# Query/key L2-norm sums of squares moved to split float32r matmuls, with paired norm steps and a second PSUM bank pair

A Trainium2 kernel in raw Bass, reviewed for correctness before it was run.

## The reference

~~~python
import math
import jax
import jax.numpy as jnp
from jax import lax
import numpy as np
D_MODEL = 2048
BATCH = 1
SEQ = 256
DEPTH = 2
CHUNK = 64
GDN_HEADS = 8
GDN_HEAD_DIM = 128
GDN_WIDTH = GDN_HEADS * GDN_HEAD_DIM
GDN_CONV = 4
CONV_WIDTH = 1024
CONV_KERNEL = 31
ATT_HEADS = 8
ATT_KV_HEADS = 2
ATT_HEAD_DIM = 128
ATT_WIDTH = ATT_HEADS * ATT_HEAD_DIM
ATT_KV_WIDTH = ATT_KV_HEADS * ATT_HEAD_DIM
IDX_HEADS = 8
IDX_HEAD_DIM = 64
TOPK_MAX = 256
QBLOCK = 128
REL_BUCKETS = 32
REL_MAX_DIST = 128
N_BRANCH = 3
EPS = 1e-6
IN_SPLITS = (3 * GDN_WIDTH, GDN_WIDTH, GDN_HEADS, GDN_HEADS, 2 * CONV_WIDTH, CONV_WIDTH,
             ATT_WIDTH, ATT_KV_WIDTH, ATT_KV_WIDTH, ATT_WIDTH, IDX_HEADS * IDX_HEAD_DIM,
             IDX_HEAD_DIM, IDX_HEADS, N_BRANCH * D_MODEL)
N_IN = sum(IN_SPLITS)
kernel_name = 'hybrid_gdn_conformer_dsa_trunk'
def rms_norm(x, g):
    xf = x.astype(jnp.float32)
    y = xf * lax.rsqrt(jnp.mean(xf * xf, axis=-1, keepdims=True) + EPS)
    return (y * g.astype(jnp.float32)).astype(x.dtype)
def layer_norm(x, g, b):
    xf = x.astype(jnp.float32)
    mu = jnp.mean(xf, axis=-1, keepdims=True)
    var = jnp.mean(jnp.square(xf - mu), axis=-1, keepdims=True)
    y = (xf - mu) * lax.rsqrt(var + EPS)
    return (y * g.astype(jnp.float32) + b.astype(jnp.float32)).astype(x.dtype)
def l2_norm(x):
    xf = x.astype(jnp.float32)
    return xf * lax.rsqrt(jnp.sum(xf * xf, axis=-1, keepdims=True) + EPS)
def causal_depthwise_conv(x, w):
    k = w.shape[0]
    return lax.conv_general_dilated(
        x, w[:, None, :].astype(x.dtype), window_strides=(1,), padding=[(k - 1, 0)],
        dimension_numbers=('NWC', 'WIO', 'NWC'), feature_group_count=x.shape[-1])
def split_columns(p):
    outs = []
    start = 0
    for size in IN_SPLITS:
        outs.append(p[..., start:start + size])
        start += size
    return outs
def t5_bucket(rel):
    nb = REL_BUCKETS // 2
    max_exact = nb // 2
    offset = jnp.where(rel > 0, nb, 0)
    n = jnp.abs(rel)
    nf = jnp.maximum(n, 1).astype(jnp.float32)
    large = max_exact + (jnp.log(nf / max_exact) / math.log(REL_MAX_DIST / max_exact)
                         * (nb - max_exact)).astype(jnp.int32)
    large = jnp.minimum(large, nb - 1)
    return offset + jnp.where(n < max_exact, n, large)
def gated_delta_rule(q, k, v, g, beta):
    bsz, seq, nh, dk = q.shape
    dv = v.shape[-1]
    nc = seq // CHUNK
    f32 = jnp.float32
    def chunks(t):
        return t.astype(f32).reshape(bsz, nc, CHUNK, nh, -1).transpose(0, 1, 3, 2, 4)
    qc = chunks(q) * (dk ** -0.5)
    kc = chunks(k)
    vc = chunks(v)
    gc = jnp.cumsum(chunks(g[..., None])[..., 0], axis=-1)
    bc = chunks(beta[..., None])
    pos = jnp.arange(CHUNK)
    incl = pos[:, None] >= pos[None, :]
    strict = pos[:, None] > pos[None, :]
    decay = jnp.exp(jnp.where(incl, gc[..., :, None] - gc[..., None, :], -jnp.inf))
    kb = kc * bc
    a_strict = jnp.where(strict, jnp.einsum('bnhid,bnhjd->bnhij', kb, kc) * decay, 0.0)
    eye = jnp.eye(CHUNK, dtype=f32)
    t_inv = lax.linalg.triangular_solve(eye + a_strict, jnp.broadcast_to(eye, a_strict.shape),
                                        left_side=True, lower=True)
    u = t_inv @ (vc * bc)
    w = t_inv @ (kb * jnp.exp(gc)[..., None])
    intra = jnp.where(incl, jnp.einsum('bnhid,bnhjd->bnhij', qc, kc) * decay, 0.0)
    def step(state, inp):
        q_i, k_i, u_i, w_i, g_i, a_i = inp
        v_new = u_i - w_i @ state
        o_i = (q_i * jnp.exp(g_i)[..., None]) @ state + a_i @ v_new
        g_last = g_i[..., -1]
        k_dec = k_i * jnp.exp(g_last[..., None] - g_i)[..., None]
        state = state * jnp.exp(g_last)[..., None, None] + jnp.einsum('bhcd,bhce->bhde', k_dec, v_new)
        return state, o_i
    xs = tuple(jnp.moveaxis(t, 1, 0) for t in (qc, kc, u, w, gc, intra))
    s0 = jnp.zeros((bsz, nh, dk, dv), f32)
    _, o = lax.scan(step, s0, xs)
    return o.transpose(1, 0, 3, 2, 4).reshape(bsz, seq, nh, dv).astype(v.dtype)
def dsa_sparse_attention(q, k, v, q_idx, k_idx, w_idx, rel_bias):
    bsz, seq = q.shape[:2]
    topk = min(TOPK_MAX, seq // 4)
    nblk = seq // QBLOCK
    grp = ATT_HEADS // ATT_KV_HEADS
    key_pos = jnp.arange(seq)
    f32 = jnp.float32
    k_idx_f = k_idx.astype(f32)
    def block(i):
        start = i * QBLOCK
        qb = lax.dynamic_slice_in_dim(q, start, QBLOCK, axis=1)
        qib = lax.dynamic_slice_in_dim(q_idx, start, QBLOCK, axis=1).astype(f32)
        wib = lax.dynamic_slice_in_dim(w_idx, start, QBLOCK, axis=1).astype(f32)
        qpos = start + jnp.arange(QBLOCK)
        s_idx = jnp.einsum('bqhd,bsd->bqhs', qib, k_idx_f) * (IDX_HEAD_DIM ** -0.5)
        score = jnp.einsum('bqh,bqhs->bqs', wib * (IDX_HEADS ** -0.5), jax.nn.relu(s_idx))
        admissible = (key_pos[None, :] // CHUNK) <= (qpos[:, None] // CHUNK)
        score = jnp.where(admissible[None], score, -jnp.inf)
        _, sel = lax.top_k(score, topk)
        valid = (sel // CHUNK) <= (qpos[None, :, None] // CHUNK)
        kg = jax.vmap(lambda kk, ii: kk[ii])(k, sel).astype(f32)
        vg = jax.vmap(lambda vv, ii: vv[ii])(v, sel).astype(f32)
        qg = qb.reshape(bsz, QBLOCK, ATT_KV_HEADS, grp, ATT_HEAD_DIM).astype(f32)
        logits = jnp.einsum('bqhgd,bqnhd->bqhgn', qg, kg) * (ATT_HEAD_DIM ** -0.5)
        bias = rel_bias[t5_bucket(sel - qpos[None, :, None])].astype(f32)
        bias = bias.reshape(bsz, QBLOCK, topk, ATT_KV_HEADS, grp).transpose(0, 1, 3, 4, 2)
        logits = jnp.where(valid[:, :, None, None, :], logits + bias, -jnp.inf)
        p = jax.nn.softmax(logits, axis=-1)
        o = jnp.einsum('bqhgn,bqnhd->bqhgd', p, vg)
        return o.reshape(bsz, QBLOCK, ATT_WIDTH).astype(q.dtype)
    out = lax.map(block, jnp.arange(nblk))
    return out.transpose(1, 0, 2, 3).reshape(bsz, seq, ATT_WIDTH)
def setup_inputs(seed: int = 0) -> dict:
    key = jax.random.key(seed)
    ks = jax.random.split(key, 24)
    d = D_MODEL
    def nrm(k, shape, scale):
        return jax.random.normal(k, shape, jnp.float32) * scale
    return {
        'x': nrm(ks[0], (BATCH, SEQ, d), 1.0),
        'c': nrm(ks[1], (BATCH, d), 1.0),
        'rel_bias': nrm(ks[2], (REL_BUCKETS, ATT_HEADS), 0.5),
        'w_ada': nrm(ks[3], (DEPTH, d, 3 * d), 0.5 * d ** -0.5),
        'b_ada': nrm(ks[4], (DEPTH, 3 * d), 0.02),
        'norm_g': 1.0 + nrm(ks[5], (DEPTH, d), 0.02),
        'w_in': nrm(ks[6], (DEPTH, d, N_IN), d ** -0.5),
        'b_gate': nrm(ks[7], (DEPTH, N_BRANCH * d), 0.02),
        'conv_a_w': nrm(ks[8], (DEPTH, GDN_CONV, 3 * GDN_WIDTH), GDN_CONV ** -0.5),
        'a_log': jnp.log(jax.random.uniform(ks[9], (DEPTH, GDN_HEADS), jnp.float32, 1.0, 16.0)),
        'dt_bias': -4.0 + nrm(ks[10], (DEPTH, GDN_HEADS), 0.5),
        'gdn_norm_g': 1.0 + nrm(ks[11], (DEPTH, GDN_HEAD_DIM), 0.02),
        'w_proj_a': nrm(ks[12], (DEPTH, GDN_WIDTH, d), GDN_WIDTH ** -0.5),
        'conv_b_w': nrm(ks[13], (DEPTH, CONV_KERNEL, CONV_WIDTH), CONV_KERNEL ** -0.5),
        'conv_b_b': nrm(ks[14], (DEPTH, CONV_WIDTH), 0.02),
        'ln_b_g': 1.0 + nrm(ks[15], (DEPTH, CONV_WIDTH), 0.02),
        'ln_b_b': nrm(ks[16], (DEPTH, CONV_WIDTH), 0.02),
        'w_proj_b': nrm(ks[17], (DEPTH, CONV_WIDTH, d), CONV_WIDTH ** -0.5),
        'q_norm_g': 1.0 + nrm(ks[18], (DEPTH, ATT_HEAD_DIM), 0.02),
        'k_norm_g': 1.0 + nrm(ks[19], (DEPTH, ATT_HEAD_DIM), 0.02),
        'w_proj_c': nrm(ks[20], (DEPTH, ATT_WIDTH, d), ATT_WIDTH ** -0.5),
        'w_out': nrm(ks[21], (DEPTH, d, d), d ** -0.5),
    }
def reference(x, c, rel_bias, w_ada, b_ada, norm_g, w_in, b_gate, conv_a_w, a_log, dt_bias,
              gdn_norm_g, w_proj_a, conv_b_w, conv_b_b, ln_b_g, ln_b_b, w_proj_b, q_norm_g,
              k_norm_g, w_proj_c, w_out):
    bsz, seq, _ = x.shape
    f32 = jnp.float32
    cond = jax.nn.silu(c)
    for layer in range(DEPTH):
        shift, scale, gate = jnp.split((cond @ w_ada[layer] + b_ada[layer])[:, None, :], 3, axis=-1)
        h = rms_norm(x, norm_g[layer]) * (1.0 + scale) + shift
        (qkv_a, z_a, beta_raw, alpha_raw, glu_in, z_b, q_c, k_c, v_c, z_c,
         q_i, k_i, w_i, gate_raw) = split_columns(h @ w_in[layer])
        qkv_a = jax.nn.silu(causal_depthwise_conv(qkv_a, conv_a_w[layer]))
        q_a, k_a, v_a = (t.reshape(bsz, seq, GDN_HEADS, GDN_HEAD_DIM) for t in jnp.split(qkv_a, 3, axis=-1))
        beta = jax.nn.sigmoid(beta_raw.astype(f32))
        g = -jnp.exp(a_log[layer].astype(f32)) * jax.nn.softplus(alpha_raw.astype(f32) + dt_bias[layer])
        o_a = gated_delta_rule(l2_norm(q_a), l2_norm(k_a), v_a, g, beta)
        y_a = rms_norm(o_a, gdn_norm_g[layer]).reshape(bsz, seq, GDN_WIDTH) * jax.nn.silu(z_a)
        a_half, b_half = jnp.split(glu_in, 2, axis=-1)
        u = causal_depthwise_conv(a_half * jax.nn.sigmoid(b_half), conv_b_w[layer]) + conv_b_b[layer]
        y_b = jax.nn.silu(layer_norm(u, ln_b_g[layer], ln_b_b[layer])) * jax.nn.silu(z_b)
        q_c = rms_norm(q_c.reshape(bsz, seq, ATT_HEADS, ATT_HEAD_DIM), q_norm_g[layer])
        k_c = rms_norm(k_c.reshape(bsz, seq, ATT_KV_HEADS, ATT_HEAD_DIM), k_norm_g[layer])
        v_c = v_c.reshape(bsz, seq, ATT_KV_HEADS, ATT_HEAD_DIM)
        o_c = dsa_sparse_attention(q_c, k_c, v_c, q_i.reshape(bsz, seq, IDX_HEADS, IDX_HEAD_DIM),
                                   k_i, w_i, rel_bias)
        y_c = o_c * jax.nn.silu(z_c)
        g_a, g_b, g_c = jnp.split(jax.nn.sigmoid(gate_raw + b_gate[layer]), 3, axis=-1)
        merged = (g_a * (y_a @ w_proj_a[layer]) + g_b * (y_b @ w_proj_b[layer])
                  + g_c * (y_c @ w_proj_c[layer]))
        x = x + gate * (merged @ w_out[layer])
    return x
_drawn_inputs = setup_inputs
def setup_inputs(seed=0):
    import zlib
    import numpy as np
    out = dict(_drawn_inputs(seed))
    spreads = {}
    factors = {'rel_bias': 4.21,
     'b_ada': 3.475,
     'norm_g': 7.317,
     'b_gate': 8.0,
     'gdn_norm_g': 8.0,
     'conv_b_b': 8.0,
     'ln_b_g': 8.0,
     'ln_b_b': 8.0,
     'q_norm_g': 8.0,
     'k_norm_g': 8.0}
    for name, (base, spread) in spreads.items():
        noise = np.random.default_rng([zlib.crc32(name.encode()), seed]).standard_normal(out[name].shape)
        drawn = base * np.exp(spread * noise) if base else spread * noise
        out[name] = jnp.asarray(drawn.astype(out[name].dtype))
    for name, factor in factors.items():
        out[name] = (out[name] * factor).astype(out[name].dtype)
    return out
~~~

## The kernel before

This version passed the check below.

Parts that the change does not touch are left out, as marked.

~~~python
from contextlib import ExitStack
import math
import numpy as np
import concourse.bass as bass
from concourse import mybir
F32 = mybir.dt.float32
F32R = mybir.dt.float32r
ALU = mybir.AluOpType
ACT = mybir.ActivationFunctionType
AX = mybir.AxisListType
P = 128
D = 2048
T = 256
DEPTH = 2
KT = D // P
HEADS = 8
CHUNK = 64
NCH = T // CHUNK
TT = T // P
TAPS_A = 4
TAPS_B = 31
CW = 1024
CT = CW // P
KVH = 2
IH, IDIM = 8, 64
TOPK = 64
BUCKETS = 32
EPS = 1e-6
NEG = -3.0e38
TAKEN = -3.39e38
COL = {}
# ... lines 32 to 37 left out
N_IN = _at
MISC = IDIM + 3 * HEADS
MH = IDIM
HK = 2
GW = 512
HC = P * HK * GW
RING = 4
SPLITS = 4 * RING
STAGES = 8
G_IN = KT // HK
G_PR = CT // HK
GROUPS = 2 + 1 + 1 + 4 + 6 + 2 + 2 + 2 + 12 + 12 + 4
HCL = 36 * G_IN + 12 * G_PR
GATE = {"a": 0, "b": 1, "c": 2}
PIECE = {}
# ... lines 53 to 60 left out
PAR = {}
# ... lines 62 to 67 left out
NP = _at
BASE = 16
LEVELS = 2
CON = {}
# ... lines 72 to 76 left out
NCONST = _at
# ... lines 78 to 116 left out
def trunk(nc, xt, cvec, rel_bias, w_ada, w_first, w_piece, w_misc, b_gate, params, consts, hot, out):
    ctx = ExitStack()
    with ctx:
# ... lines 120 to 155 left out
        rbt = tiny("rbt", [HEADS])
        epsb = tiny("epsb", [3])
        rq = tiny("rq", [HEADS * TT])
        modr = tiny("modr", [D // 32])
# ... lines 160 to 166 left out
        yl = sb("yl", 122, [CT, T], F32R)
        qkv = sb("qkv", 130, [24, T])
        qg, kdec, uu = qkv[:, 0:8, :], qkv[:, 8:16, :], qkv[:, 16:24, :]
        aT = sb("aT", 154, [HEADS, TT, CHUNK])
        pad = TAPS_B - 1
# ... lines 172 to 178 left out
        qi = sb("qi", 114, [4, T])
        bias = sb("bias", 118, [3 * HEADS * P])
        sqk = sb("sqk", 146, [10, T])
        probs = sb("probs", 154, [HEADS, T])
        rl = sb("rl", 162, [HEADS, T])
        pt = sb("pt", 162, [TT, HEADS, P])
        oc = sb("oc", 170, [CT, T])
        mraw = sb("mraw", 187, [KT, MISC])
        mh = sb("mh", 187, [KT, MISC], F32R, KT * MISC * 4)
        ml = sb("ml", 187, [KT, MISC], F32R, 2 * KT * MISC * 4)
        mrow = sb("mrow", 205, [T])
        glt = sb("glt", 162, [4, T])
        glt1 = sb("glt1", 166, [4, T])
        cacc = sb("cacc", 192, [4, T])
        ctan = sb("ctan", 196, [4, T])
        zs = [sb("zs0", 187, [CT, T]), sb("zs1", 195, [CT, T])]
        zt = sb("zt", 203, [4, T])
        zsc = sb("zsc", 98, [CT, T])
        ztc = sb("ztc", 118, [4, T])
        nsq = [sb("nsq0", 195, [4, T]), sb("nsq1", 199, [4, T])]
        kn = sb("kn", 187, [2, T])
        vs = sb("vs", 191, [2, T])
        vb = sb("vb", 193, [2, TT, P])
        kbg = sb("kbg", 195, [2, TT, P])
        nn = sb("nn", 197, [4, CHUNK])
        tm = sb("tm", 199, [4, CHUNK])
        um = sb("um", 201, [4, CHUNK])
        xm = sb("xm", 189, [4, CHUNK])
        dec = sb("dec", 190, [4, CHUNK])
        gb = sb("gb", 205, [4, P])
        dd = sb("dd", 199, [4, CHUNK])
        rows = sb("rows", 174, [BASE, 4, BASE])
        step = sb("step", 178, [4, BASE])
        egr = sb("egr", 203, [4, P])
        state = sb("state", 187, [HEADS, P])
        vnew = [sb("vnew0", 191, [HEADS, P]), sb("vnew1", 94, [HEADS, P])]
        wq = sb("wq", 162, [HEADS, NCH - 1, P])
        otok = [sb("otok0", 174, [HEADS, P]), kdec[:, :, 0:P]]
        lst = sb("lst", 132, [2, T])
        lnt = sb("lnt", 122, [CT, T])
        lss = sb("lss", 130, [2, T])
        xs = sb("xs", 130, [KT, T])
        adaw = [sb(f"adaw{n}", at, [2, 2, GW]) for n, at in enumerate((154, 162, 187, 195))]
        modw = [sb("modw0", 146, [D]), sb("modw1", 162, [D])]
        acc = sb("acc", 170, [2, D])
# ... lines 224 to 228 left out
        ps = nc.alloc_psum_tensor("ps", [P, 8, 512], F32)
        pb = [ps[:, 4 + n, :] for n in range(4)]
        rstp = ps[:, 5, T:2 * T]
        skew = nc.dram_tensor("skew", (HEADS, P, 2 * T), F32, kind="Internal").ap()
        x1 = nc.dram_tensor("x1", (P, KT * T), F32, kind="Internal").ap()
        sems = {}
        def sem(name):
            if name not in sems:
                sems[name] = ctx.enter_context(nc.semaphore(name))
            return sems[name]
        def c_(name, at=0, n=None):
            o, s = CON[name]
            return con[:, o + at:o + at + (n or s)]
        ident, ones = c_("ident"), c_("ones")
        def p_(layer, name, at=0, n=None):
            o, s = PAR[name]
# ... lines 245 to 251 left out
        SHIFT, SCALE, GATING = 0, 1, 2
        def merged_ps(q):
            return ps[:, MERGED_B[q]:MERGED_B[q] + 2, :].rearrange("p b (c t) -> p (b c) t", t=T)
        TURN = G_IN + G_PR
        UNIT_A, UNIT_S = 4, 3
        UNIT_W = (UNIT_A, 7, 11, KT - 1, KT)
        ADA_SIDE = 2
        NORM = (2, 0, 1, 3)
        SCALE_AT = {(0, 4): 4, (0, 6): 5, (0, 7): 6, (1, 1): 7, (1, 3): 8, (1, 5): 9, (1, 7): 10,
# ... lines 261 to 264 left out
        def turn_units(layer, br, last):
            if br == "b":
                part = (layer, GATING, UNIT_A) if not last else (layer + 1, SHIFT, 0)
            elif br == "a":
                part = (layer + 1, SHIFT, UNIT_A) if not last else (layer + 1, SCALE, 0)
            return part if br != "c" and part[0] < DEPTH else None
        CONV_EARLY, CONV_MISC = 23, 16
        GATING_T, SHIFT_T, SCALE_T, TILES_T, MERGED_T = 4, 8, 11, 15, 4
        MERGED_B = (0, 4, 6, 2)
        PREP_K, PREP_QK = 1, 6
        INV_X = [18, 21]
        INV_Y = [19, 22]
        HALF = CHUNK // 2
        CHUNKS = (slice(0, CHUNK), slice(CHUNK, 2 * CHUNK))
        def halves(ap, level, upper):
            w = BASE << level
            if len(ap.shape) == 2:
                return ap.rearrange("p (g u s) -> p g u s", u=2, s=w)[:, :, upper, :]
            return ap.rearrange("p m (g u s) -> p m g u s", u=2, s=w)[:, :, :, upper, :]
        block = ctx.enter_context(nc.Block())
        @block.sync
        def _(sp):
            sp.dma_start(craw[:], cvec).then_inc(sem("c_landed"), 16)
            sp.dma_start(con[:, 0:2 * P], consts[:, 0:2 * P]).then_inc(sem("con_landed"), 16)
            sp.dma_start(hotsb[0:BUCKETS, :], hot).then_inc(sem("hot_landed"), 16)
            sp.dma_start(rbt[0:BUCKETS, :], rel_bias).then_inc(sem("rb_landed"), 16)
            def masks_load():
                sp.dma_start(con[:, 2 * P:], consts[:, 2 * P:]).then_inc(sem("masks_landed"), 16)
            def ada_load(n):
                q, j = n // 8, n % 8
                if n >= 4:
                    sp.wait_ge(sem("ada_used"), n - 3)
                sp.dma_start(adaw[j % 4][:], w_first[n]).then_inc(ada_landed[j % 4], 16)
                if n == 2:
                    sp.dma_start(xs[:], xt.rearrange("p (k t) -> p k t", t=T)).then_inc(sem("x_landed"), 16)
                    sp.dma_start(par[:], params).then_inc(sem("par_landed"), 16)
            def store(layer):
                dst = out if layer == DEPTH - 1 else x1
# ... lines 303 to 308 left out
            for layer in range(DEPTH):
# ... lines 310 to 315 left out
                def group(name, g, hc, n=G_IN, units=()):
                    for j in range(n):
                        stream(name, g, j, hc + j, j % RING)
                        if j in units:
                            units[j]()
                def mod_load(l, part, kt, u, s):
                    sp.wait_ge(sem("mod_used"), u + 1)
                    sp.dma_start(modw[s][:], w_ada[l, bass.ds(kt * P, P), part * D:(part + 1) * D]
                                 ).then_inc(mod_landed[s], 16)
                hc = h0
# ... lines 326 to 434 left out
        def _(act):
            A = nc.scalar
# ... lines 437 to 472 left out
            for layer in range(DEPTH):
# ... lines 474 to 523 left out
                for n, dst in enumerate((qk[:, 0:4], qk[:, 4:8], None, qi[:])):
# ... lines 525 to 532 left out
                    if n < 2:
                        A.activation(sqk[:, 4 * n:4 * n + 4], pairv(n), ACT.Square)
                        A.activation(dst, pairv(n), ACT.Copy, scale=p_(layer, "q_g")).then_inc(gemm_free[n], 1)
                    elif n == 2:
                        kpart = ps[:, 0, :].rearrange("p (c t) -> p c t", t=T)
                        A.activation(sqk[:, 8:10], kpart, ACT.Square).then_inc(sem("sqk_ready"), 1)
                        A.copy(qk[:, 8:10], kpart)
                        A.copy(vt[:], ps[:, 1, :].rearrange("p (c t) -> p c t", t=T)).then_inc(gemm_free[0], 1)
# ... lines 541 to 548 left out
                A.activation(sqk[:, 8:10], pb[3].rearrange("p (c t) -> p c t", t=T), ACT.Sqrt,
                             bias=epsb[:, 0:1], scale=1.0 / P)
                A.activation(rq[:], pb[2][:, 0:HEADS * TT], ACT.Sqrt, bias=epsb[:, 2:3]).then_inc(sem("qk_rms"), 1)
                act.wait_ge(sem("tok_ready"), L1)
                tanh_half(gt2[:], tok[:, :, HEADS:2 * HEADS]).then_inc(sem("beta_tanh"), 1)
                act.wait_ge(sem("soft_in"), L1)
                A.activation(gt1[:], gt1[:], ACT.Exp, scale=-1.0)
                A.activation(ea[:], p_(layer, "a_log"), ACT.Exp)
                A.drain()
                A.activation(gt1[:], gt1[:], ACT.Ln, bias=1.0).then_inc(sem("soft_out"), 1)
                def attend_relu(qb):
                    keys = P * (qb + 1)
# ... lines 561 to 566 left out
                def attend_exp(qb, h0=0, h1=HEADS):
                    keys = P * (qb + 1)
                    act.wait_ge(sem("max_ready"), 2 * layer + qb + 1)
                    for h in range(h0, h1):
                        last = A.activation(probs[:, h, 0:keys], probs[:, h, 0:keys], ACT.Exp, bias=mx[:, h:h + 1],
                                            accum_out=ssum[:, h:h + 1])
                    if h1 == HEADS:
                        last.then_inc(sem("exp_ready"), 1)
                    if qb == 0:
                        act.wait_ge(sem("gc_ready"), L1)
                        A.activation(beg[:], gc[:, 0], ACT.Exp)
                        A.activation(kde[:], kde[:], ACT.Exp).then_inc(sem("dec_exp"), 1)
                def attend_pt(qb):
                    act.wait_ge(sem("pt_done"), 2 * layer + qb + 1)
                    for kt in range(qb + 1):
                        last = A.copy(pt[:, kt, :, :],
                                      ps[:, 4 + 2 * kt:6 + 2 * kt, :].rearrange("p b (c t) -> p (b c) t", t=P))
                    last.then_inc(sem("pt_ready"), 1)
                def attend_out(qb):
                    act.wait_ge(sem("pv_done"), 2 * layer + qb + 1)
                    A.copy(oc[:, :, qb * P:(qb + 1) * P], ps[:, 4:6, :].rearrange("p b (c t) -> p (b c) t", t=P)
                           ).then_inc(sem("oc_ready"), 1)
                def norm_sq(n):
                    act.wait_ge(sem("silu_done"), L1)
                    if n >= 2:
                        act.wait_ge(sem("normed"), 4 * layer + n - 1)
                    at = 4 * NORM[n]
                    A.activation(nsq[n % 2][:], qkv[:, at:at + 4], ACT.Square).then_inc(sem("nsq_ready"), 1)
                def norm_rs(n):
                    act.wait_ge(sem("norm_ss"), 4 * layer + n + 1)
                    A.activation(nsq[n % 2][:], ps[:, 6:8, :].rearrange("p b (c t) -> p (b c) t", t=T), ACT.Ln,
                                 bias=epsb[:, 1:2])
                    A.drain()
                    A.activation(nsq[n % 2][:], nsq[n % 2][:], ACT.Exp, scale=-0.5).then_inc(sem("nrs_ready"), 1)
                def yc_high(half):
                    act.wait_ge(sem("yc_ready"), 2 * layer + half + 1)
                    part = slice(4 * half, 4 * half + 4)
                    A.copy(yh[:, part], oc[:, part]).then_inc(sem("yc_high"), 1)
                steps = [attend_relu, attend_exp, attend_pt, attend_out]
                for n in range(8):
                    if n < 5:
                        rounds(hc, RING)
                        steps[n % 4](n // 4)
                        rounds(hc + RING, RING)
                    elif n == 6:
                        rounds(hc, 1)
                        attend_exp(1, 0, 4)
                        rounds(hc + 1, 1, 1)
                        attend_exp(1, 4, HEADS)
                        rounds(hc + 2, 3, 2)
                        attend_pt(1)
                        rounds(hc + 5, 3, 1)
                    elif n == 5:
                        rounds(hc, G_IN)
                        act.wait_ge(sem("conv_a"), 6 * layer + n)
                        tanh_half(ctan[:], cacc[:]).then_inc(sem("conv_a_tanh"), 1)
                    else:
                        norm_sq(0)
                        norm_sq(1)
                        rounds(hc, 1)
                        attend_out(1)
                        norm_rs(0)
                        rounds(hc + 1, 2, 1)
                        norm_sq(2)
                        norm_rs(1)
                        rounds(hc + 3, 2, 3)
                        yc_high(0)
                        norm_sq(3)
                        norm_rs(2)
                        rounds(hc + 5, 2, 1)
                        norm_rs(3)
                        rounds(hc + 7, 1, 3)
                    hc += 2 * RING
                    if 1 <= n <= 6 and n != 5:
                        act.wait_ge(sem("conv_a"), 6 * layer + n)
                        tanh_half(ctan[:], cacc[:]).then_inc(sem("conv_a_tanh"), 1)
                    if n >= 6:
                        act.wait_ge(sem("w_used"), hc)
                        act.wait_ge(sem("zt_free"), 6 * layer + n - 5)
                        tanh_half(ztc[:], pairv(n % 2)).then_inc(sem("zt_ready"), 1)
                yc_high(1)
                def gate_tanh(i, n):
                    act.wait_ge(sem("gate_sum"), i + (n + 1))
                    act.wait_ge(sem("gate_free"), i + (n + 1))
                    tanh_half(gate[:], ps[:, 0:2, :]).then_inc(sem("gate_ready"), 1)
                    act.wait_ge(sem("gate_ready"), i + (n + 1))
                    act.sem_inc(gemm_free[0], 1)
                with act.Fori(0, 4) as i:
                    n1 = i + (4 * layer + 1)
                    at = i * TURN + hc
                    rounds(at, 1)
                    act.wait_ge(sem("prep_d"), n1)
                    A.activation(nn[:], nn[:], ACT.Exp, scale=-1.0)
                    A.activation(dec[:], dec[:], ACT.Exp)
                    A.activation(egr[:], pb[0].rearrange("p (c t) -> p c t", t=P), ACT.Exp
                                 ).then_inc(sem("prep_exp"), 1)
                    rounds(at + 1, G_IN, 1)
# ... lines 664 to 690 left out
                act.wait_ge(sem("ln_var"), L1)
                A.activation(lst[:, 1], pb[3][:, T:2 * T], ACT.Sqrt, bias=epsb[:, 0:1], scale=1.0 / CW
                             ).then_inc(sem("ln_rms"), 1)
                rounds(hc + 10, 1, 2)
# ... lines 695 to 704 left out
                act.wait_ge(sem("o_ss"), L1)
                A.activation(orms[:], oss[:], ACT.Sqrt, bias=epsb[:, 1:2], scale=4.0 / P).then_inc(sem("o_rms"), 1)
                rounds(hc + 1, 3, 1)
                act.wait_ge(sem("ln_out"), L1)
# ... lines 709 to 770 left out
        def _(pe):
            M = nc.tensor
# ... lines 773 to 843 left out
            def ada_sum(q):
# ... lines 845 to 849 left out
                mm.then_inc(sem("ada_turned"), 1)
            def mod_sum(part, n):
                pe.wait_ge(sem("mod_turned"), n)
                by_quadrant = modr[:].rearrange("p (j q) -> p q j", q=4)
# ... lines 854 to 857 left out
            H = (ah, al)
            Y = (yh, yl)
            for layer in range(DEPTH):
# ... lines 861 to 902 left out
                def qk_sums():
                    pe.wait_ge(sem("ub_ready"), L1)
                    pe.wait_ge(sem("sqk_ready"), L1)
                    for h in range(HEADS):
                        for tt in range(TT):
                            M.matmul(pb[2][:, h * TT + tt:h * TT + tt + 1], sqk[:, h, tt * P:(tt + 1) * P],
                                     ones[:, 0:1], start=True, stop=True)
                    M.matmul(pb[3], ones, sqk[:, 8:10].rearrange("p c t -> p (c t)"), start=True, stop=True
                             ).then_inc(sem("qk_ss"), 1)
                def index_scores(qb):
# ... lines 913 to 918 left out
                    else:
                        pe.wait_ge(sem("oc_ready"), 2 * layer + 1)
                    for h in range(IH):
                        r = slice(64 * (h % 2), 64 * (h % 2) + 64)
# ... lines 923 to 925 left out
                def logits(qb):
# ... lines 927 to 929 left out
                    if qb == 0:
                        pe.wait_ge(sem("g_ready"), L1)
                        pe.wait_ge(sem("masks_landed"), 16)
                        for n, m in enumerate(("tri", "blk")):
                            M.matmul(pb[0][:, P + n * 16:P + n * 16 + 16], c_(m),
                                     gdec[:].rearrange("p a h -> p (a h)"), start=True, stop=True)
# ... lines 936 to 941 left out
                    pe.wait_ge(sem("probs_ready"), 2 * layer + qb + 1)
                    if qb == 0:
                        pe.wait_ge(sem("gc_ready"), L1)
                    for kt in range(qb + 1):
                        for h in range(HEADS):
                            mm = M.transpose(ps[:, 4 + 2 * kt + h // 4, (h % 4) * P:(h % 4 + 1) * P],
                                             probs[:, h, kt * P:(kt + 1) * P], ident)
                    mm.then_inc(sem("pt_done"), 1)
                def values(qb):
                    pe.wait_ge(sem("pt_ready"), 2 * layer + qb + 1)
                    for kv in range(KVH):
                        for kt in range(qb + 1):
                            mm = M.matmul(ps[:, 4 + kv, :], vt[:, kt, kv * P:(kv + 1) * P],
                                          pt[:, kt, 4 * kv:4 * kv + 4, :].rearrange("p h t -> p (h t)"),
                                          start=kt == 0, stop=kt == qb)
                    mm.then_inc(sem("pv_done"), 1)
                steps = [index_scores, logits, turn_probs, values]
                def norm_sums(n):
                    pe.wait_ge(sem("nsq_ready"), 4 * layer + n + 1)
                    if n:
                        pe.wait_ge(sem("nrs_ready"), 4 * layer + n)
                    for b in range(2):
                        mm = M.matmul(pb[2 + b], ones, nsq[n % 2][:, 2 * b:2 * b + 2].rearrange("p c t -> p (c t)"),
                                      start=True, stop=True)
                    mm.then_inc(sem("norm_ss"), 1)
                inside = {0: {1: [turn_misc, qk_sums], 4: [lambda: index_scores(0)]}, 2: {4: [lambda: turn_probs(0)]},
                          6: {10: [lambda: turn_probs(1)]},
                          7: {4 * m + 2: [lambda m=m: norm_sums(m)] for m in range(4)}}
                for n in range(8):
                    if n not in (0, 2, 6):
                        steps[n % 4](n // 4)
                    group(n % 2, H, before=inside.get(n))
                with pe.Fori(0, 4) as i:
                    n1 = i + (4 * layer + 1)
                    def block4(o, f):
                        for a in range(2):
                            for tt in range(TT):
                                m = 2 * a + tt
                                mm = f(o[:, m * P:(m + 1) * P], a, slice(tt * P, (tt + 1) * P), m)
                        return mm
                    def by_chunk(f):
                        for a in range(2):
                            for tt in range(TT):
                                for r in CHUNKS:
                                    mm = f(a, 2 * a + tt, r, slice(tt * P + r.start, tt * P + r.stop))
                        return mm
                    def prep_k():
                        pe.wait_ge(sem("prep_in"), n1)
                        block4(pb[0], lambda o, a, t, m: M.matmul(o, gb[:, m], c_("tri"), start=True, stop=True)
                               ).then_inc(sem("prep_rows"), 1)
                        pe.wait_ge(sem("nrs_ready"), 4 * L1)
                        pe.wait_ge(sem("prep_wT"), n1)
                        block4(pb[3], lambda o, a, t, m: M.transpose(o, vs[:, a, t], ident))
                        block4(pb[2], lambda o, a, t, m: M.transpose(o, kn[:, a, t], ident)
                               ).then_inc(sem("prep_kv"), 1)
                        pe.wait_ge(sem("uu_taken"), n1)
                        by_chunk(lambda a, m, r, tr: M.matmul(pb[1][r, m * CHUNK:(m + 1) * CHUNK], kn[:, a, tr],
                                                              kn[:, a, tr], start=True, stop=True)
                                 ).then_inc(sem("prep_gram"), 1)
                    def prep_qk():
                        pe.wait_ge(sem("prep_kvs"), n1)
                        block4(pb[2], lambda o, a, t, m: M.matmul(
                            o, kn[:, a, t], qkv[:, bass.ds(i * 2 + a, 1), t].rearrange("p a t -> p (a t)"),
                            start=True, stop=True)).then_inc(sem("prep_s"), 1)
                    def inv_x(lv):
# ... lines 1007 to 1053 left out
                def ln_sum():
                    pe.wait_ge(sem("inv_u"), (LEVELS + 1) * 4 * L1)
                    pe.wait_ge(sem("prep_wT"), 4 * L1 + 1)
                    pe.wait_ge(sem("ln_tiles"), L1)
                    M.matmul(pb[3][:, 0:T], ones, lss[:, 0], start=True, stop=True).then_inc(sem("ln_sum"), 1)
                def ln_var():
                    pe.wait_ge(sem("ln_sq"), L1)
                    M.matmul(pb[3][:, T:2 * T], ones, lss[:, 1], start=True, stop=True).then_inc(sem("ln_var"), 1)
                def scan_w(c):
                    pe.wait_ge(sem("scan_s"), 3 * layer + c)
# ... lines 1064 to 1085 left out
                def turn_o():
# ... lines 1087 to 1091 left out
                    mm.then_inc(sem("o_turned"), 1)
                group(0, H, before={1: [ln_sum], 2: [lambda: scan_o(0)], 6: [lambda: scan_w(1)],
                                    9: [lambda: scan_o(1)], 13: [lambda: scan_w(2)]})
                group(1, H, before={0: [lambda: scan_o(2)], 4: [lambda: scan_w(3), ln_var],
                                    7: [lambda: scan_o(3)]})
                group(0, H, before={8: [turn_o]})
                group(1, H)
# ... lines 1099 to 1108 left out
                def turn_merged(q):
# ... lines 1110 to 1119 left out
                    mm.then_inc(sem("merged_turned"), 1)
                gate_turns(3, 0, 1, before={GATING_T: [lambda: mod_sum(GATING, 3 * layer + 1)]})
                gate_turns(3, 1, 2)
                gate_turns(3, 3, 1, before={SHIFT_T: [lambda: mod_sum(SHIFT, 3 * layer + 2)]} if layer < DEPTH - 1 else None,
                           before_proj={2 * q + 2: [lambda q=q: turn_merged(q)] for q in range(3)})
                hc += 4 * TURN
                gn = [gn[0] + 4, gn[1] + 4]
                group(0, H, quarter=("merged_split", 4 * layer, 2),
                      before={MERGED_T: [lambda: turn_merged(3)]})
                group(1, H)
                group(0, H)
                steps = None
                if layer < DEPTH - 1:
                    steps = {SCALE_T: [lambda: mod_sum(SCALE, 3 * L1)]}
                    steps[TILES_T] = [lambda: sum_tiles(L1)]
                group(1, H, before=steps)
                if layer < DEPTH - 1:
                    for half in range(2):
                        sum_squares(L1, 3, half)
                assert hc == L1 * HCL
        @block.vector
        def _(dve):
            V = nc.vector
            def done(s):
                V.drain().then_inc(sem(s), 1)
            def pairv(pair):
                return ps[:, 2 * pair:2 * pair + 2, :].rearrange("p b (c t) -> p (b c) t", t=T)
            V.memset(epsb[:, 0:1], EPS)
            V.memset(epsb[:, 1:2], 4 * EPS)
            V.memset(epsb[:, 2:3], P * EPS)
            done("eps_ready")
            for n in range(2):
                dve.sem_inc(sem("mod_used"), 1)
            for name in ("glt_free", "gate_free", "zt_free", "gbias_free", "uu_taken"):
                dve.sem_inc(sem(name), 1)
            dve.wait_ge(sem("cond_tanh"), 1)
            V.scalar_tensor_tensor(cond[:], cond[:], 1.0, craw[:], ALU.add, ALU.mult)
            V.drain()
            V.tensor_scalar(cond[:], cond[:], 0.5, None, ALU.mult)
            def normed_x():
                dve.wait_ge(sem("rms_ready"), 1)
                V.reciprocal(rst[:], rst[:])
                V.drain()
            def normed_quarter(q):
                V.tensor_tensor(merged[:, 4 * q:4 * q + 4], xs[:, 4 * q:4 * q + 4],
                                spread(rst[:], 1, [P, 4, T]), ALU.mult)
# ... lines 1166 to 1185 left out
            def mod_unit(kt, u, s, which, last=KT - 1, first=UNIT_A):
# ... lines 1187 to 1198 left out
                if kt == KT - 1:
# ... lines 1200 to 1202 left out
                    V.tensor_reduce(modr[:], ps[:, 4:8, :].rearrange("p b (n j) -> p (b n) j", j=32), AX.X, ALU.add
                                    ).then_inc(sem("mod_turned"), 1)
            def mods_from(layer, part):
                dst = gout[:] if part == GATING else mods[:, part * KT:(part + 1) * KT]
                return V.tensor_tensor(dst, pb[0][:, part * KT:(part + 1) * KT],
# ... lines 1208 to 1230 left out
            for layer in range(DEPTH):
# ... lines 1232 to 1314 left out
                dve.wait_ge(sem("mh_ready"), L1)
                V.tensor_tensor(ml[:], mraw[:], mh[:].bitcast(F32), ALU.subtract).then_inc(sem("misc_split"), 1)
                conv_b(1, CONV_MISC, TAPS_B)
                conv_b_out(1)
# ... lines 1319 to 1390 left out
                def cumulated():
                    V.tensor_copy(gc[:], pb[0][:, P:P + 32].rearrange("p (n a h) -> p n a h", n=2, a=TT))
                    V.drain()
                    V.tensor_tensor(kde[:], gc[:, 1], gc[:, 0], ALU.subtract).then_inc(sem("gc_ready"), 1)
                def conv_a(i):
                    dve.wait_ge(sem("w_used"), hc + (i + 1) * G_IN)
# ... lines 1397 to 1457 left out
                def prep_inputs(i):
                    V.tensor_copy(gb[:].rearrange("p (a c) t -> p a c t", a=2),
                                  spread(gdec[:, :, bass.ds(i * 2, 2)].rearrange("p c a -> p a c"), 3, [P, 2, TT, P]))
                    V.tensor_copy(kn[:], qkv[:, bass.ds(i * 2 + 8, 2), :])
                    V.tensor_copy(vs[:], qkv[:, bass.ds(i * 2 + 16, 2), :]).then_inc(sem("prep_in"), 1)
                def prep_turn(i):
                    n1 = i + (4 * layer + 1)
# ... lines 1465 to 1506 left out
                    for k in range(BASE - 1, 0, -1):
                        V.tensor_tensor(step[:, :, 0:k], rows[:, k, :, 0:k],
                                        td[:, :, k:k + 1].broadcast_to([P, 4, k]), ALU.mult)
                        V.drain()
                        V.tensor_tensor(td[:, :, 0:k], td[:, :, 0:k], step[:, :, 0:k], ALU.subtract)
                        V.drain()
                    V.tensor_tensor(tc.rearrange("p m (u s) -> p m u s", u=2), spread(td, 2, [P, 4, 2, BASE]),
# ... lines 1514 to 1527 left out
                    V.tensor_copy(elast[:, bass.ds(i * 2, 2), :],
                                  egr[:].rearrange("p (a c) (x t) -> p a (c x) t", a=2, t=CHUNK)[:, :, :, CHUNK - 1])
                    q = qkv[:, 2 * i:2 * i + 2, :].rearrange("p a (c t) -> p a c t", t=CHUNK)
                    e = egr[:].rearrange("p (a c) (u t) -> p a (c u) t", a=2, u=2)
                    V.tensor_tensor(wq[:, 2 * i:2 * i + 2, 0:3:2, 0:CHUNK], q[:, :, 1:4:2], e[:, :, 1:4:2], ALU.mult)
                    V.tensor_tensor(wq[:, 2 * i:2 * i + 2, 1, CHUNK:P], q[:, :, 2], e[:, :, 2], ALU.mult)
                    gate_add(i, hc, 12 * layer)
                    for lv in range(LEVELS):
# ... lines 1536 to 1542 left out
                        V.tensor_tensor(u, u, pb[3][:, 0:4 * HALF].rearrange("p (m g s) -> p m g s", m=4, s=BASE << lv),
                                        ALU.subtract).then_inc(sem("inv_u"), 1)
                        if lv < LEVELS - 1:
                            dve.wait_ge(sem("inv_yt"), n1)
                            t = halves(tm[:], lv, 0)
                            V.tensor_tensor(t, t, pb[1][:, 0:4 * HALF].rearrange("p (m g s) -> p m g s", m=4,
                                                                                 s=BASE << lv),
                                            ALU.subtract).then_inc(sem("inv_t"), 1)
                    if i < 3:
                        prep_inputs(i + 1)
                    merge(i, hc, 12 * layer, True)
                    dve.wait_ge(sem("prep_uw"), n1)
                    V.tensor_copy(uu[:, bass.ds(i * 2, 2), :].rearrange("p a (c t) -> p a c t", c=TT), bank(1)
                                  ).then_inc(sem("uu_taken"), 1)
                def split_yc(half):
                    dve.wait_ge(sem("yc_high"), 2 * layer + half + 1)
                    part = slice(4 * half, 4 * half + 4)
                    s = V.tensor_tensor(yl[:, part], oc[:, part], yh[:, part].bitcast(F32), ALU.subtract)
                    if half:
                        s.then_inc(sem("y_split"), 1)
                def ln_tiles():
                    V.tensor_reduce(lss[:, 0], ub[:].rearrange("p c t -> p t c"), AX.X, ALU.add
                                    ).then_inc(sem("ln_tiles"), 1)
                def norm_qk(*ms):
                    for m in ms:
                        part = slice(4 * NORM[m], 4 * NORM[m] + 4)
                        dve.wait_ge(sem("nrs_ready"), 4 * layer + m + 1)
                        V.scalar_tensor_tensor(qkv[:, part], qkv[:, part], P ** -0.5 if NORM[m] < 2 else 1.0,
                                               nsq[m % 2][:], ALU.mult, ALU.mult).then_inc(sem("normed"), 1)
                z_silu(0, 0, zsc)
                dve.wait_ge(sem("masks_landed"), 16)
                dve.wait_ge(sem("oc_ready"), 2 * L1)
                V.scalar_tensor_tensor(oc[:, 0:4], oc[:, 0:4], 0.5, zsc[:, 0:4], ALU.mult, ALU.mult)
                done("yc_ready")
                norm_qk(0, 1)
                V.drain()
                prep_inputs(0)
                split_yc(0)
                norm_qk(2, 3)
                V.drain()
                z_silu(1, 1, zsc)
                hc += 2 * G_IN
                V.scalar_tensor_tensor(oc[:, 4:8], oc[:, 4:8], 0.5, zsc[:, 4:8], ALU.mult, ALU.mult)
                done("yc_ready")
                for i in range(4):
                    prep_turn(i)
                hc += 4 * TURN
                def scan_v(c):
                    tt, r = c // 2, slice(CHUNK * (c % 2), CHUNK * (c % 2) + CHUNK)
                    u = uu[r, :, tt * P:(tt + 1) * P]
                    if c == 0:
                        V.tensor_copy(vnew[0][r], u).then_inc(sem("scan_v"), 1)
                    else:
                        dve.wait_ge(sem("scan_w"), 3 * layer + c)
                        V.tensor_tensor(vnew[c % 2][r], u, ps[r, 4:6, :].rearrange("p b (c t) -> p (b c) t", t=P),
                                        ALU.subtract).then_inc(sem("scan_v"), 1)
                def scan_s(c):
                    dve.wait_ge(sem("scan_k"), 3 * layer + c + 1)
# ... lines 1601 to 1615 left out
                V.drain()
                V.tensor_tensor(ub[:, 0:4], ub[:, 0:4], spread(lst[:, 0], 1, [P, 4, T]), ALU.subtract)
                scan_s(0)
                V.tensor_tensor(ub[:, 4:8], ub[:, 4:8], spread(lst[:, 0], 1, [P, 4, T]), ALU.subtract)
                scan_v(1)
                V.tensor_tensor(lnt[:, 0:4], ub[:, 0:4], ub[:, 0:4], ALU.mult)
# ... lines 1622 to 1661 left out
                dve.wait_ge(sem("yh_ready"), 2 * layer + 1)
                V.tensor_tensor(yl[:], ub[:], yh[:].bitcast(F32), ALU.subtract).then_inc(sem("y_split"), 1)
                gating_units(2, 3)
                z_silu(5, 1, zs[0])
# ... lines 1666 to 1690 left out
                dve.wait_ge(sem("yh_ready"), 2 * layer + 2)
                V.tensor_tensor(yl[:], qg, yh[:].bitcast(F32), ALU.subtract).then_inc(sem("y_split"), 1)
                dve.wait_ge(sem("mod_summed"), 3 * layer + 1)
                mods_from(layer, GATING)
# ... lines 1695 to 1737 left out
def kernel(x, c, rel_bias, w_ada, b_ada, norm_g, w_in, b_gate, conv_a_w, a_log, dt_bias, gdn_norm_g, w_proj_a,
# ... lines 1739 to 1781 left out
    aps = {n: nc.dram_tensor(n, a.shape, F32, kind="ExternalInput").ap() for n, a in arrays.items()}
    aps["out"] = nc.dram_tensor("yt", (P, KT * T), F32, kind="ExternalOutput").ap()
# ... lines 1784 to 1788 left out
~~~

## The change

The sums of squares behind the q/k L2 norm were plain fp32 matmuls against `ones`. The change splits each square into a rounded float32r high part (`nhi`, from ScalarE) and a remainder (`nlo`, from VectorE, in place over `nsq`), and sums both with a float32r `ones_r`. Alternate quarters use PSUM banks 6–7 and 4–5, so the Ln and Exp steps run in pairs (`norm_rs(0, 1)`, `norm_rs(2, 3)`) with fewer switches of function. The places of the sums inside the projection group move to suit the new order.

~~~diff
--- before.py
+++ after.py
@@ -195,8 +195,11 @@
         zt = sb("zt", 203, [4, T])
         zsc = sb("zsc", 98, [CT, T])
         ztc = sb("ztc", 118, [4, T])
         nsq = [sb("nsq0", 195, [4, T]), sb("nsq1", 199, [4, T])]
+        nlo = [sb("nlo0", 195, [4, T], F32R), sb("nlo1", 199, [4, T], F32R)]
+        nhi = [sb("nhi0", 154, [4, T], F32R), sb("nhi1", 158, [4, T], F32R)]
+        ones_r = sb("ones_r", 84, [P], F32R)
         kn = sb("kn", 187, [2, T])
         vs = sb("vs", 191, [2, T])
         vb = sb("vb", 193, [2, TT, P])
         kbg = sb("kbg", 195, [2, TT, P])
@@ -280,8 +283,10 @@
             w = BASE << level
             if len(ap.shape) == 2:
                 return ap.rearrange("p (g u s) -> p g u s", u=2, s=w)[:, :, upper, :]
             return ap.rearrange("p m (g u s) -> p m g u s", u=2, s=w)[:, :, :, upper, :]
+        def norm_ps(n):
+            return ps[:, 4:6, :] if n % 2 else ps[:, 6:8, :]
         block = ctx.enter_context(nc.Block())
         @block.sync
         def _(sp):
             sp.dma_start(craw[:], cvec).then_inc(sem("c_landed"), 16)
@@ -590,15 +595,18 @@
                     act.wait_ge(sem("silu_done"), L1)
                     if n >= 2:
                         act.wait_ge(sem("normed"), 4 * layer + n - 1)
                     at = 4 * NORM[n]
-                    A.activation(nsq[n % 2][:], qkv[:, at:at + 4], ACT.Square).then_inc(sem("nsq_ready"), 1)
-                def norm_rs(n):
-                    act.wait_ge(sem("norm_ss"), 4 * layer + n + 1)
-                    A.activation(nsq[n % 2][:], ps[:, 6:8, :].rearrange("p b (c t) -> p (b c) t", t=T), ACT.Ln,
-                                 bias=epsb[:, 1:2])
+                    A.activation(nsq[n % 2][:], qkv[:, at:at + 4], ACT.Square)
+                    A.activation(nhi[n % 2][:], qkv[:, at:at + 4], ACT.Square).then_inc(sem("nsq_ready"), 1)
+                def norm_rs(*ns):
+                    for n in ns:
+                        act.wait_ge(sem("norm_ss"), 4 * layer + n + 1)
+                        A.activation(nsq[n % 2][:], norm_ps(n).rearrange("p b (c t) -> p (b c) t", t=T), ACT.Ln,
+                                     bias=epsb[:, 1:2])
                     A.drain()
-                    A.activation(nsq[n % 2][:], nsq[n % 2][:], ACT.Exp, scale=-0.5).then_inc(sem("nrs_ready"), 1)
+                    for n in ns:
+                        A.activation(nsq[n % 2][:], nsq[n % 2][:], ACT.Exp, scale=-0.5).then_inc(sem("nrs_ready"), 1)
                 def yc_high(half):
                     act.wait_ge(sem("yc_ready"), 2 * layer + half + 1)
                     part = slice(4 * half, 4 * half + 4)
                     A.copy(yh[:, part], oc[:, part]).then_inc(sem("yc_high"), 1)
@@ -621,22 +629,20 @@
                         act.wait_ge(sem("conv_a"), 6 * layer + n)
                         tanh_half(ctan[:], cacc[:]).then_inc(sem("conv_a_tanh"), 1)
                     else:
                         norm_sq(0)
-                        norm_sq(1)
                         rounds(hc, 1)
                         attend_out(1)
-                        norm_rs(0)
+                        norm_sq(1)
                         rounds(hc + 1, 2, 1)
+                        norm_rs(0, 1)
+                        rounds(hc + 3, 2, 3)
                         norm_sq(2)
-                        norm_rs(1)
-                        rounds(hc + 3, 2, 3)
                         yc_high(0)
                         norm_sq(3)
-                        norm_rs(2)
-                        rounds(hc + 5, 2, 1)
-                        norm_rs(3)
-                        rounds(hc + 7, 1, 3)
+                        rounds(hc + 5, 1, 1)
+                        norm_rs(2, 3)
+                        rounds(hc + 6, 2, 2)
                     hc += 2 * RING
                     if 1 <= n <= 6 and n != 5:
                         act.wait_ge(sem("conv_a"), 6 * layer + n)
                         tanh_half(ctan[:], cacc[:]).then_inc(sem("conv_a_tanh"), 1)
@@ -956,18 +962,22 @@
                                           start=kt == 0, stop=kt == qb)
                     mm.then_inc(sem("pv_done"), 1)
                 steps = [index_scores, logits, turn_probs, values]
                 def norm_sums(n):
-                    pe.wait_ge(sem("nsq_ready"), 4 * layer + n + 1)
-                    if n:
-                        pe.wait_ge(sem("nrs_ready"), 4 * layer + n)
+                    pe.wait_ge(sem("nsq_split"), 4 * layer + n + 1)
+                    if n == 1:
+                        pe.wait_ge(sem("oc_ready"), 2 * L1)
+                    if n >= 2:
+                        pe.wait_ge(sem("nrs_ready"), 4 * layer + n - 1)
                     for b in range(2):
-                        mm = M.matmul(pb[2 + b], ones, nsq[n % 2][:, 2 * b:2 * b + 2].rearrange("p c t -> p (c t)"),
-                                      start=True, stop=True)
+                        for part in (nhi, nlo):
+                            mm = M.matmul(norm_ps(n)[:, b], ones_r[:],
+                                          part[n % 2][:, 2 * b:2 * b + 2].rearrange("p c t -> p (c t)"),
+                                          start=part is nhi, stop=part is nlo)
                     mm.then_inc(sem("norm_ss"), 1)
                 inside = {0: {1: [turn_misc, qk_sums], 4: [lambda: index_scores(0)]}, 2: {4: [lambda: turn_probs(0)]},
                           6: {10: [lambda: turn_probs(1)]},
-                          7: {4 * m + 2: [lambda m=m: norm_sums(m)] for m in range(4)}}
+                          7: {at: [lambda m=m: norm_sums(m)] for m, at in enumerate((2, 6, 13, 15))}}
                 for n in range(8):
                     if n not in (0, 2, 6):
                         steps[n % 4](n // 4)
                     group(n % 2, H, before=inside.get(n))
@@ -1143,8 +1153,9 @@
             def done(s):
                 V.drain().then_inc(sem(s), 1)
             def pairv(pair):
                 return ps[:, 2 * pair:2 * pair + 2, :].rearrange("p b (c t) -> p (b c) t", t=T)
+            V.memset(ones_r[:].bitcast(F32), 1.0)
             V.memset(epsb[:, 0:1], EPS)
             V.memset(epsb[:, 1:2], 4 * EPS)
             V.memset(epsb[:, 2:3], P * EPS)
             done("eps_ready")
@@ -1562,23 +1573,32 @@
                         s.then_inc(sem("y_split"), 1)
                 def ln_tiles():
                     V.tensor_reduce(lss[:, 0], ub[:].rearrange("p c t -> p t c"), AX.X, ALU.add
                                     ).then_inc(sem("ln_tiles"), 1)
+                def norm_low(*ms):
+                    for m in ms:
+                        dve.wait_ge(sem("nsq_ready"), 4 * layer + m + 1)
+                        V.tensor_tensor(nlo[m % 2][:], nsq[m % 2][:], nhi[m % 2][:].bitcast(F32), ALU.subtract
+                                        ).then_inc(sem("nsq_split"), 1)
                 def norm_qk(*ms):
                     for m in ms:
                         part = slice(4 * NORM[m], 4 * NORM[m] + 4)
                         dve.wait_ge(sem("nrs_ready"), 4 * layer + m + 1)
                         V.scalar_tensor_tensor(qkv[:, part], qkv[:, part], P ** -0.5 if NORM[m] < 2 else 1.0,
                                                nsq[m % 2][:], ALU.mult, ALU.mult).then_inc(sem("normed"), 1)
+                norm_low(0)
                 z_silu(0, 0, zsc)
                 dve.wait_ge(sem("masks_landed"), 16)
                 dve.wait_ge(sem("oc_ready"), 2 * L1)
                 V.scalar_tensor_tensor(oc[:, 0:4], oc[:, 0:4], 0.5, zsc[:, 0:4], ALU.mult, ALU.mult)
                 done("yc_ready")
+                norm_low(1)
                 norm_qk(0, 1)
                 V.drain()
                 prep_inputs(0)
+                norm_low(2)
                 split_yc(0)
+                norm_low(3)
                 norm_qk(2, 3)
                 V.drain()
                 z_silu(1, 1, zsc)
                 hc += 2 * G_IN
~~~

## The check

The check is the build for the chip, then a run in the instruction-level simulator with its race detector on. The run must end, and the outputs must be finite and agree with the reference within bounds. The ways it can end:

A. it passes
B. a data race: two accesses to the same memory (SBUF, PSUM or DRAM) that nothing orders, a PSUM bank conflict among them
C. a semaphore race: a wait that different increments can meet, or an increment or clear that is not ordered with a wait and can change what the wait sees
D. deadlock or hang: instructions wait on each other for ever, whether the build finds the cycle, the simulator stops, or the run times out
E. NaN or inf turns up in an output or on the way
F. wrong values: finite, but they differ from the reference by more than the check allows
G. a read of memory that was never written or still holds another tile's data, or an access out of bounds
H. the build refuses the kernel: no space, an operand or instruction that the hardware rules do not allow, or a check of the builder such as low-precision accumulation
I. the chip stops the program with an error

## The review, before the run

**Order of ScalarE against TensorE in group 7 (least trusted).** ScalarE both rounds the weights that TensorE consumes and waits for sums that TensorE issues between those weights. The two orders must therefore interlock exactly.

A group has `G_IN = KT // HK` = 8 weight items of two k-tiles each, so `before` index s sits ahead of k-tile s, which belongs to item s // 2. The old code confirms this scale. Its sums sat at 2, 6, 10 and 14, and its `norm_rs(0..3)` calls followed the rounding of items 0, 2, 4 and 6. `turn_probs(1)` at 10 fits too: `attend_pt(1)` comes after items 0–4.

New ScalarE order for n == 7:
- `norm_sq(0)`, item 0, `attend_out(1)`, `norm_sq(1)`, items 1–2, `norm_rs(0, 1)`.
- Items 3–4, `norm_sq(2)`, `yc_high(0)`, `norm_sq(3)`.
- `rounds(hc + 5, 1, 1)`, which is item 5.
- `norm_rs(2, 3)`, then `rounds(hc + 6, 2, 2)`, which is items 6–7.

New TensorE places are `enumerate((2, 6, 13, 15))`.
- `norm_sums(0)` at 2 comes after item 0, and `norm_sums(1)` at 6 comes after items 0–2. Both are rounded before `norm_rs(0, 1)`.
- `norm_sums(2)` at 13 comes after k-tile 12, the first of item 6. `norm_sums(3)` at 15 comes after k-tile 14, the first of item 7.
- `norm_rs(2, 3)` waits for `norm_ss` to reach 4·layer+3 and then 4·layer+4, before ScalarE rounds item 6.

In layer 0, TensorE stops at k-tile 12 for the rounded item 6. ScalarE stops at `act.wait_ge(sem("norm_ss"), 4 * layer + n + 1)` with n = 2, while the count is 2. VectorE stops in `norm_qk(2, 3)` on `nrs_ready` ≥ 3. No other visible line rounds item 6. The calls 1 + 2 + 2 + 1 + 2 cover the eight items, each once. Places of at most 11 for both sums, or rounding items 6–7 before `norm_rs(2, 3)`, would break the cycle. The hidden body of `group` would have to lag its weights by more than an item to escape.

**First half of the handshake.** `norm_low(0)` precedes `z_silu(0, 0, zsc)` and needs only `nsq_ready` 1. `norm_low(1)` follows `oc_ready`, which `attend_out(1)` has given. `norm_sq(2)` and `norm_sq(3)` wait for `normed` 1 and 2, and `norm_qk(0, 1)` supplies both. This part progresses.

**SBUF reuse.** `nhi` (154–162 KiB) lies over `probs`. Its last reader is `turn_probs(1)`, and ScalarE has passed `pt_done` in `attend_pt(1)`. `nlo` overwrites `nsq` element for element after `nsq_ready`. TensorE reads it after `nsq_split`, and ScalarE overwrites it after `norm_ss`. `aT`, also at 154, is used in the later prep phase.

**Completion of both squares.** One increment on the `nhi` activation covers the earlier `nsq` activation on the same in-order engine, as the existing `sqk` code does.

**PSUM.** Banks 4–5 hold the attention values until `attend_out(1)`. `norm_sums(1)` waits for `oc_ready` 2·L1. For n = 2 and 3, `nrs_ready` ≥ 4·layer+n−1 protects the earlier sum in the same banks. `prep_k` writes bank 4 before its `nrs_ready` wait, and `prep_in` no longer implies the last Ln. The weight item ahead of it is rounded after `norm_rs(2, 3)`, so the order would still hold.

**Counts.** `nsq_ready`, `nsq_split`, `norm_ss`, `nrs_ready` and `normed` are each meant to rise by four per layer, matching the 4·layer offsets.

**Numerics and dtypes.** The high part plus the remainder restores nearly full fp32, and 1.0 is exact in `ones_r`. Each pair of products opens with `start=part is nhi` and closes on `nlo`. The memset through `bitcast(F32)` is the only float32r operand in view that is not written as F32R, a small build risk. Whether 84 KiB is free cannot be seen.

Chances: A 7%, B 3%, C 1%, D 80%, E 1%, F 2%, G 1%, H 4%, I 1%.

Forecast: D.

## The result

The version failed with a data race.

~~~text
PsumBankConflict: PSUM bank conflict (core 0): Activation READ(ps) and the earlier PE WRITE(ps) both use PSUM bank 4, partitions 0-31, and nothing orders them: the earlier instruction is PE instruction #3282 and engine Activation is only synchronized with PE instructions through #3263. Two engines may not access one 2048-byte PSUM bank within the same 32-partition quadrant at the same time, reads included and whether or not their bytes overlap (here partitions 0-127 on PE and 0-127 on Activation): the bank is one single-ported RAM per partition and the hardware does not arbitrate. On trn2 the NEFF runs to completion and NRT reports TRAINIUM_NC_ERROR_TYPE_PSUM_COLLISION (NRT_EXEC_COMPLETED_WITH_ERR, code 1004), a colliding read can return corrupted data and a colliding Activation or DVE write is mostly dropped; measured for every pairing of a PE write, an Activation read or write and a DVE read or write in one block, clean across quadrants and across banks. Order the two with a semaphore wait, or put them on different banks. (neuron-cc's scheduler fences such pairs, in a pass concourse does not run; Tile serializes the accesses to each PSUM bank.)
Prior Instruction I-7650 :  PE Matmult wait:S[prep_in]>=R[PE_tmp_7647] out=[dt.float32@ps_set+2048:[[4096, 128], [1, 128]]] in=[dt.float32@con_54_set+256:[[976, 128], [1, 128]], dt.float32@gb_132_set:[[512, 128], [1, 128]]] start_tensor_calc=True stop_tensor_calc=True tile_size=(128, 128) tile_position=(0, 0) 
Current Instruction I-2439 : ACT Activation wait:S[norm_ss]>=4 out=[dt.float32@nsq1_117_set:[[1024, 128], [1, 1024]]] in=[dt.float32@ps_set+2048:[[4096, 128], [1, 1024]], dt.float32@epsb_76_set+1:[[3, 128], [1, 1]], 1, 0] func=ActivationFunctionType.Ln 
~~~

## The repair

A later version passed the same check. Against the failing version:

~~~diff
--- before.py
+++ after.py
@@ -991,21 +991,21 @@
                         return mm
                     def by_chunk(f):
                         for a in range(2):
                             for tt in range(TT):
                                 for r in CHUNKS:
                                     mm = f(a, 2 * a + tt, r, slice(tt * P + r.start, tt * P + r.stop))
                         return mm
                     def prep_k():
                         pe.wait_ge(sem("prep_in"), n1)
+                        pe.wait_ge(sem("nrs_ready"), 4 * L1)
                         block4(pb[0], lambda o, a, t, m: M.matmul(o, gb[:, m], c_("tri"), start=True, stop=True)
                                ).then_inc(sem("prep_rows"), 1)
-                        pe.wait_ge(sem("nrs_ready"), 4 * L1)
                         pe.wait_ge(sem("prep_wT"), n1)
                         block4(pb[3], lambda o, a, t, m: M.transpose(o, vs[:, a, t], ident))
                         block4(pb[2], lambda o, a, t, m: M.transpose(o, kn[:, a, t], ident)
                                ).then_inc(sem("prep_kv"), 1)
                         pe.wait_ge(sem("uu_taken"), n1)
                         by_chunk(lambda a, m, r, tr: M.matmul(pb[1][r, m * CHUNK:(m + 1) * CHUNK], kn[:, a, tr],
                                                               kn[:, a, tr], start=True, stop=True)
                                  ).then_inc(sem("prep_gram"), 1)
                     def prep_qk():
~~~

## Why

**The fault.** The change gives the odd quarters of the norm sums a new PSUM home: `return ps[:, 4:6, :] if n % 2 else ps[:, 6:8, :]`. Before it, every norm sum sat in banks 6–7.

After the norm sums, the next user of those banks in view is `prep_k`, and its waits still fit the old layout. Since `pb = [ps[:, 4 + n, :] for n in range(4)]`, `pb[0]` is bank 4. The failing `prep_k` runs in this order:

1. `pe.wait_ge(sem("prep_in"), n1)`
2. `block4(pb[0], ...)`: four matmuls that fill bank 4
3. `pe.wait_ge(sem("nrs_ready"), 4 * L1)`
4. `block4(pb[3], ...)` and `block4(pb[2], ...)`: banks 7 and 6

Step 3 protected banks 6–7 and came soon enough for them. Bank 4 is written ahead of it.

**Why `prep_in` does not help.** For the first trip it is raised in `prep_inputs(0)`. VectorE calls that after `norm_qk(0, 1)`, which needs `nrs_ready` only up to 4·layer+2. `norm_low(2)` and `norm_low(3)` come later in VectorE's code, so `prep_in` says nothing about the fourth Ln.

**Matching the message.** The ScalarE instruction is an Ln that waits for `norm_ss` ≥ 4. By `4 * layer + n + 1` that is layer 0, n = 3. It reads 1024 columns from element 2048. At 512 per bank these are banks 4–5.

The PE instruction waits on `prep_in`, writes element 2048 with 128 columns, and reads `gb` from offset 0, so it is the first matmul of `block4(pb[0], ...)`. It belongs to layer 0, i = 0. Any later trip lies behind trip 0's wait for `nrs_ready` ≥ 4, which needs the Exp that follows this Ln.

**More than a port conflict.** Bank 4 holds the b = 0 half of the n = 3 sums. `NORM[3]` is 3, so these are `qkv` rows 12 and 13. The four `pb[0]` matmuls cover all 512 columns of the bank. In the reported order PE wrote before the Ln read, so the Ln would take other data for its sums. The run stopped at the conflict, so resulting values were not run.

**The repair.** It moves `pe.wait_ge(sem("nrs_ready"), 4 * L1)` above the `pb[0]` block. `nrs_ready` rises by one per Exp, four per layer. The count 4·L1 is reached only by the n = 3 Exp, which ScalarE issues after both Ln steps and `A.drain()`. `prep_k` therefore cannot write bank 4 until that layer's last Ln has finished reading. This cures the race, since the required order now exists.

It adds no cycle. The sums that the Ln steps need are earlier in PE's own program, and VectorE's `norm_low(2)` and `norm_low(3)` wait on nothing from `prep_k`. On trips 1 to 3 the wait is already met.

**What has nothing to do with it.** The repair keeps the float32r split, `ones_r`, the `nhi`/`nlo` placements, the paired `norm_rs` and the places `(2, 6, 13, 15)`. The repaired version passed with all of them.

**Not settled.** The bodies of `rounds` and `group` are left out, so how PE reaches `prep_k` before the Ln of n = 3 is not shown. The run shows only that no weight on that path is held back until after that Ln. That PE #3263 is the last matmul of `norm_sums(3)` is likely, not shown.

## On a chip

Yes, it could do harm on a chip. The Trainium skill's PSUM page states that a TensorE write and a ScalarE read in one bank and quadrant at the same time are not arbitrated: the run ends with status 1004 and the reader mostly gets wrong data. By the code, even without overlap in time, an early `pb[0]` block would replace the sums that the Ln still has to read; whether it comes early on a chip depends on timing and was not run.

## The review in hindsight

The review reached the exact place and then closed it on a guess: "`prep_k` writes bank 4 before its `nrs_ready` wait, and `prep_in` no longer implies the last Ln. The weight item ahead of it is rounded after `norm_rs(2, 3)`, so the order would still hold."

The last sentence rests on the same assumption as the deadlock forecast, that `rounds(hc + 6, 2, 2)` must run before PE can pass the last items. The bodies of `rounds` and `group` are left out. The review admitted that a longer lag would break the argument, yet gave D 80% and B 3%. The run refutes it: the Ln's wait for `norm_ss` ≥ 4 was met, and PE had gone on to `prep_k`.

The two conclusions also hung together. If the weights run far enough ahead, the deadlock goes and the race can appear, so much of the doubt about D should have gone to B.

Visible lines were enough to suspect the race. `norm_ps` put n = 3 in banks 4–5, and the only explicit guard in `prep_k` against its reader, `nrs_ready` ≥ 4·L1, stood below the `pb[0]` write. The words "no longer" are a small slip: `prep_inputs(0)` stood after `norm_qk(0, 1)` before the change too, and was harmless to the sums because they were in banks 6–7, written below the `nrs_ready` wait.

## What to carry to other kernels

When a change moves a result to other PSUM banks, list the next writer of each new bank and find the wait that orders it after the last reader. A wait already in that writer may stand after its first store, because it was placed for the old banks. Ask for an explicit semaphore edge rather than one inferred from pacing through a path whose code has not been read. If a single unread assumption closes one suspicion and supports another, work out both outcomes before choosing.
